# A change to a kernel

A Trainium2 kernel in raw Bass. Each change is traced through the code before it is run; then its result is given, and at the end why.

## The inputs

From the reference program:

~~~python
D_MODEL = 1024
BATCH = 1
SEQ = 256
DEPTH = 1
MEM_LEN = 256
MEM_HEADS = 4
MEM_HEAD_DIM = D_MODEL // MEM_HEADS
A_HEADS = 8
A_HEAD_DIM = 64
A_WIDTH = A_HEADS * A_HEAD_DIM
MOBA_BLOCK = 256
MOBA_TOPK = 3
B_HEADS = 4
B_QK_DIM = 64
B_V_DIM = 2 * B_QK_DIM
B_QK_WIDTH = B_HEADS * 2 * B_QK_DIM
B_WIDTH = B_HEADS * B_V_DIM
MIX_WIDTH = A_WIDTH + B_WIDTH
IN_WIDTH = 3 * A_WIDTH + 2 * B_QK_WIDTH + B_WIDTH
IN_SPLITS = [A_WIDTH, 2 * A_WIDTH, 3 * A_WIDTH, 3 * A_WIDTH + B_QK_WIDTH, 3 * A_WIDTH + 2 * B_QK_WIDTH]
N_ATT_HEADS = A_HEADS + B_HEADS
REL_BUCKETS = 32
REL_MAX_DIST = 128
D_FF = -(-8 * D_MODEL // (3 * 256)) * 256
Q_BLOCK = 128
EPS = 1e-6
NEG_INF = -1e30
DEPTH_2 = 2
HEAD_DIM = 64
ATTN_Q_HEADS = 8
ATTN_KV_HEADS = 2
ATTN_GROUP = ATTN_Q_HEADS // ATTN_KV_HEADS
WINDOW = 128
ATTN_BLOCK = 128
ROPE_THETA = 10000.0
ATTN_WIDTH = ATTN_Q_HEADS * HEAD_DIM
KV_WIDTH = ATTN_KV_HEADS * HEAD_DIM
CONV_WIDTH = D_MODEL // 2
SHORT_CONV_K = 3
GLA_HEADS = 4
def setup_inputs(seed=0):
    out = dict(first_inputs(seed))
    for name, value in second_inputs(seed + 1).items():
        if name != "x":
            out[name + "_2"] = value
    return out
def setup_inputs(seed=0):
    import zlib
    import numpy as np
    out = dict(_drawn_inputs(seed))
    spreads = {}
    factors = {'moba_out_g': 3.037,
     'diff_subln_g': 3.437,
     'cross_norm_g': 8.0,
     'mem_norm_g': 8.0,
     'ffn_norm_g': 3.022,
     'ffn_conv_b_2': 3.083,
     'ple_norm_2': 5.677,
     'hy_q_norm_2': 8.0,
     'hy_k_norm_2': 8.0,
     'gla_gate_bias_2': 2.961,
     'gla_o_norm_2': 3.019,
     'hy_sinks_2': 6.493}
    for name, (base, spread) in spreads.items():
        noise = np.random.default_rng([zlib.crc32(name.encode()), seed]).standard_normal(out[name].shape)
        drawn = base * np.exp(spread * noise) if base else spread * noise
        out[name] = __import__('jax').numpy.asarray(drawn.astype(out[name].dtype))
    for name, factor in factors.items():
        out[name] = (out[name] * factor).astype(out[name].dtype)
    return out
~~~

## The kernel

This version passes the check below. Parts that the changes do not touch are left out, as marked.

~~~python
from contextlib import ExitStack
import math
import numpy as np
import concourse.bass as bass
from concourse import mybir
F32 = mybir.dt.float32
F32R = mybir.dt.float32r
I32 = mybir.dt.int32
U8 = mybir.dt.uint8
ALU = mybir.AluOpType
ACT = mybir.ActivationFunctionType
AX_X = mybir.AxisListType.X
P = 128
T = 256
TT = T // P
DM = 1024
KT = DM // P
FF = 2816
FT = FF // P
U = 3
# ... lines 21 to 31 left out
C_IDENT, C_ONES, C_HALF, C_ROT, C_SWAP, C_WIN, C_FREQ = 0, 128, 256, 384, 512, 640, 896
# ... lines 33 to 50 left out
W_IN_Q = 6
FIRST, COUNT, FIRST_OUT = {}, {}, {}
# ... lines 53 to 60 left out
        self.engine, self.taken, self.sent = engine, {}, {}
        self.per_turn = {}
    def next(self, sem, events=1):
        self.taken[sem] = self.taken.get(sem, 0) + events
        return self.taken[sem]
    def one(self, sem):
        self.sent[sem] = self.sent.get(sem, 0) + 1
        return 1
# ... lines 69 to 97 left out
def program(nc, io, out):
    with ExitStack() as stack:
        place = {"at": (nc.sbuf_base + 31) // 32 * 32}
        def at(name, offset, shape, dtype=F32):
            return nc.alloc_sbuf_tensor_at(name, [P] + shape, dtype, offset=offset)
# ... lines 103 to 113 left out
        A, B = (a_hi, a_lo), (b_hi, b_lo)
        sq = sb("sq", [2, 2 * T])
        sq_sum = sb("sq_sum", [2 * T])
        mean_sq = sb("mean_sq", [2 * T])
        rough = sb("rough", [2 * T])
        newton = sb("newton", [2 * T])
        rstd = sb("rstd", [T])
        rstd_mem = sb("rstd_mem", [T])
        rstd_tok = sb("rstd_tok", [TT])
        rstd_mem_tok = sb("rstd_mem_tok", [TT])
# ... lines 124 to 130 left out
        both_g = sb("both_g", [KT])
# ... lines 132 to 139 left out
        ones = const[:, C_ONES:C_ONES + P]
# ... lines 141 to 145 left out
        H = place["at"]
        H_SIZE = 52 * 1024
        TR = H + H_SIZE
        assert TR + 20 * 1024 <= nc.sbuf_usable_end, (TR + 20 * 1024, nc.sbuf_usable_end)
        KB = 1024
        qkv = at("qkv", H, [20, T])
# ... lines 152 to 164 left out
        mem_t = at("mem_t", H + 44 * KB, [KT, T])
        q_mem = at("q_mem", H + 24 * KB, [KT, T])
# ... lines 167 to 174 stand in the diff
        gate_act = at("gate_act", TR + 6 * KB, [U, T])
# ... lines 176 to 215 left out
        gla_wlr = at("gla_wlr", TR + 16 * KB, [KT, 16])
        gla_up = at("gla_up", TR + 17 * KB, [512])
        gla_wlr_hi = at("gla_wlr_hi", TR + 16 * KB + 512, [KT, 16], F32R)
        gla_wlr_lo = at("gla_wlr_lo", TR + 19 * KB, [KT, 16], F32R)
        G = [stack.enter_context(nc.psum_tensor(f"g{i}", [P, 512], F32)) for i in range(U)]
        D = [stack.enter_context(nc.psum_tensor(f"d{i}", [P, 512], F32)) for i in range(5)]
        STAT = 4
        bias_dram = nc.dram_tensor("bias_dram", (SKEW, ATT_HEADS * N_DIST), F32, kind="Internal").ap()
        def sem(name):
            return stack.enter_context(nc.semaphore(name))
        loaded = [sem(f"loaded{i}") for i in range(U)]
        hi_done, lo_done = sem("hi_done"), sem("lo_done")
        first_half_loaded, first_half_hi, first_half_lo = sem("first_half_loaded"), sem("first_half_hi"), sem("first_half_lo")
        chunk_done, evicted = sem("chunk_done"), sem("evicted")
        full_dve, full_act = sem("full_dve"), sem("full_act")
# ... lines 231 to 237 stand in the diff
        lam_dots_done, lam_exp_done = sem("lam_dots_done"), sem("lam_exp_done")
        gate_done, act_done, tap_done, conv_done = sem("gate_done"), sem("act_done"), sem("tap_done"), sem("conv_done")
        hid_done, hid_hi_done, hid_split = sem("hid_done"), sem("hid_hi_done"), sem("hid_split")
        p_hi_done, p_split = sem("p_hi_done"), sem("p_split")
        angles_done, rope_done, qk_gained, qk_rotated, sink_done = (
            sem(s) for s in ("angles_done", "rope_done", "qk_gained", "qk_rotated", "sink_done"))
        lr_hi_done, lr_split, o_squared = sem("lr_hi_done"), sem("lr_split"), sem("o_squared")
        lr_ready, logit_done, soft_done, decay_done, expo_done, level_ready, gla_scores_done, silu_done = (
            sem(s) for s in ("lr_ready", "logit_done", "soft_done", "decay_done", "expo_done", "level_ready",
                             "gla_scores_done", "silu_done"))
        got_x = [sem(f"got_x{i}") for i in range(KT // 2)]
        got_const, got_par, got_conv, got_mem, got_bias, got_small, got_rope, got_p, got_gla = (sem(s) for s in (
            "got_const", "got_par", "got_conv", "got_mem", "got_bias", "got_small", "got_rope", "got_p", "got_gla"))
        bias_stored, masked_row, out_stored = sem("bias_stored"), sem("masked_row"), sem("out_stored")
        cleared = sem("cleared")
        act_own, dve_own, pool_own = sem("act_own"), sem("dve_own"), sem("pool_own")
# ... lines 254 to 264 left out
        def flat(ap):
            return ap.rearrange("p a t -> p (a t)")
# ... lines 267 to 270 left out
        def pair_at(ap, j):
            return as_tiles(flat(ap)[:, bass.ds(j * 2 * T, 2 * T)])
# ... lines 273 to 275 left out
            return range(b % 2 + 4 * (b // 2), 4 * (b // 2) + (4 if t else 8), 2)
# ... lines 277 to 282 stand in the diff
            count = Counts(sp)
# ... lines 284 to 332 left out
        def _(pe):
# ... lines 334 to 336 left out
            def acquire(b):
                if b in free_at:
                    pe.wait_ge(*free_at[b])
            def fill(b, last, full, drained):
                if last is not None:
                    last.then_inc(full, 1)
                due[drained] = due.get(drained, 0) + 1
                free_at[b] = (drained, due[drained])
                return free_at[b]
            def mm(out, lhsT, rhs, start=True, stop=True):
                return pe.matmul(out, lhsT, rhs, start=start, stop=stop, skip_group_check=True)
            def turn(out, src, n=P):
                return pe.transpose(out, src, ident[0:n, 0:n])
            def chunk(name, j, jm, moving, fresh=False):
                c, n = j + FIRST[name], j + FIRST_OUT[name]
                slot, bank = (FIRST[name] + jm) % U, G[(FIRST_OUT[name] + jm) % U]
                halves = isinstance(c, int) and c == 0
                if halves:
                    pe.wait_ge(first_half_lo, 1)
                else:
                    pe.wait_ge(lo_done, c + 1)
                if reused(n):
                    pe.wait_ge(evicted, n - (U - 1))
                for k in range(KT):
                    if halves and k == KT // 2:
                        pe.wait_ge(lo_done, 1)
                    if fresh:
                        pe.wait_ge(x_split, count.next(x_split))
                    for f in range(2):
                        cols = slice(k * 2 * P + f * P, k * 2 * P + (f + 1) * P)
                        to = bank[:, f * T:(f + 1) * T]
                        mm(to, w_hi[:, slot, cols], moving[0][:, k, :], k == 0 and f == 0, False)
                        mm(to, w_hi[:, slot, cols], moving[1][:, k, :], False, False)
                        last = mm(to, w_lo[:, slot, cols], moving[0][:, k, :], False, k == KT - 1)
                last.then_inc(chunk_done, 1)
            def chunk_tokens(name, j, jm, x_parts):
                c, n = j + FIRST[name], j + FIRST_OUT[name]
                slot, bank = (FIRST[name] + jm) % U, G[(FIRST_OUT[name] + jm) % U]
# ... lines 375 to 384 left out
            def turn_scale(scale, evictions):
                pe.wait_ge(evicted, evictions)
                acquire(STAT)
                for t in range(TT):
                    last = turn(D[STAT][:, t * P:(t + 1) * P], scale[:, t * P:(t + 1) * P])
                fill(STAT, last, full_dve, drained_dve)
            def chunk_k(name, j, jm, moving, k0):
                c, slot = j + FIRST[name], (FIRST[name] + jm) % U
                first = isinstance(j, int) and j == 0
# ... lines 394 to 396 left out
                for h, f in order:
# ... lines 398 to 405 left out
                    if final and h == 1 and f in (1, 3, 5) and name[:4] == "down":
                        fill(f // 2, last, full_dve, x_ready)
# ... lines 408 to 423 stand in the diff
                if j < 4:
# ... lines 425 to 442 stand in the diff
                    acquire(b)
# ... lines 444 to 447 left out
            def weigh_values(heads, values, place_of, per_bank, probs, probs_t):
                turned = {}
                for step in range(heads + 1):
# ... lines 451 to 456 left out
                    if step >= 1:
# ... lines 458 to 465 left out
                        if h % per_bank == per_bank - 1:
                            fill(b, last, full_act, drained_act)
            def half_place(h):
                return D[2 + h // 4][(h % 2) * 64:(h % 2) * 64 + 64, (h // 2 % 2) * T:(h // 2 % 2 + 1) * T]
# ... lines 470 to 481 stand in the diff
            pe.wait_ge(sq_for_pe, count.next(sq_for_pe, 2))
            acquire(STAT)
# ... lines 484 to 541 left out
            def ffn(layer, moving):
                outputs(f"up{layer}", moving)
                def body(j, jm):
                    pe.wait_ge(hid_split, count.next(hid_split, 2))
                    chunk_k(f"down{layer}", j, jm, (hid_hi, hid_lo), j * 2)
                count.each(COUNT[f"down{layer}"], body)
# ... lines 548 to 555 stand in the diff
                acquire(i)
# ... lines 557 to 597 left out
            def gla_chunk(j):
                if 4 <= j < 8:
                    chunk_tokens("gla_in", j, j % U, A)
# ... lines 601 to 607 stand in the diff
                mm(D[0][0:16, 0:T], gla_wlr_hi[:, k, :], A[0][:, k, :], k == 0, False)
# ... lines 609 to 614 stand in the diff
                acquire(b)
# ... lines 616 to 676 left out
        def _(act):
            count = Counts(act)
            count.per_turn = {s: 16 for s in loaded}
            def fn(out, in_, func=ACT.Copy, **kw):
                return act.activation(out, in_, func, **kw)
# ... lines 682 to 688 left out
            def ahead(name, j, jm):
                split_hi(j + (FIRST[name] + AHEAD), (FIRST[name] + jm + AHEAD) % U)
# ... lines 691 to 694 left out
            def hi_parts(moving, first, src, gains=None):
                for f in range(len(src)):
                    scale = {} if gains is None else {"scale": gains[f]}
                    fn(moving[0][:, first + f, :], src[f], **scale).then_inc(x_hi_done, 1)
# ... lines 699 to 708 stand in the diff
                    for f in range(2):
                        last = fn(to[:, f * T:(f + 1) * T], src[:, 2 * i + f, :], ACT.Square, scale=pcol(gain, 2 * i + f))
                last.then_inc(sq_done, 1)
            def prep(ready, moving, gain, g0=0):
# ... lines 713 to 718 stand in the diff
                act.wait_ge(mean_done, count.next(mean_done))
                fn(r[:, 0:width], m[:, 0:width], ACT.Abs_reciprocal_sqrt).then_inc(rough_done, 1)
# ... lines 721 to 747 left out
            for i in range(KT // 2):
                act.wait_ge(got_x[i], 16)
                hi_parts(A, 2 * i, [x[:, 2 * i + f, :] for f in range(2)], [pcol("mix_norm_g", 2 * i + f) for f in range(2)])
                if i == 0:
                    act.wait_ge(first_half_loaded, 16)
                    fn(w_hi[:, 0, 0:CHUNK // 2], raw[:, 0, 0:CHUNK // 2]).then_inc(first_half_hi, 1)
                if i == 1:
                    act.wait_ge(loaded[0], count.next(loaded[0], 16))
# ... lines 756 to 779 stand in the diff
            rough_rstd()
# ... lines 781 to 793 left out
            for b in range(2):
                act.wait_ge(mixed_ready, count.next(mixed_ready))
# ... lines 796 to 805 stand in the diff
# ... lines 806 to 813 left out
            def hidden_hi(j, jm, ring):
                act.wait_ge(hid_done, count.next(hid_done))
                fn(tile_at(hid_hi, j), ring[:, jm % U, :]).then_inc(hid_hi_done, 1)
            def down(layer, first=0):
# ... lines 818 to 826 stand in the diff
                    hidden_hi(j - 1, jm + 2, hid)
            loop(FT, gated_body, 3, ACT.Silu)
            hidden_hi(FT - 1, (FT - 1) % U, hid)
            down(0)
# ... lines 831 to 842 stand in the diff
            hy_ahead(2)
            for i in range(3):
                act.wait_ge(evicted, out_count("hy_in", i))
# ... lines 846 to 868 left out
            def conv_ffn(layer, moving, ple_moving):
# ... lines 870 to 872 left out
                def gelu(j, jm):
                    act.wait_ge(conv_done, count.next(conv_done))
# ... lines 875 to 883 stand in the diff
# ... lines 884 to 900 left out
                for j in range(COUNT[f"gate{layer}"]):
                    if j == 0:
                        ahead(f"gate{layer}", 0, 0)
                        rough_rstd()
                    act.wait_ge(evicted, out_count(f"gate{layer}", j))
# ... lines 906 to 911 stand in the diff
                ahead(f"gate{layer}", 3, 0)
            conv_ffn(1, A, B)
            def gla_ahead(j):
                ahead("gla_in", j, j % U)
            def decays(i):
# ... lines 917 to 924 stand in the diff
            gla_ahead(2)
            act.wait_ge(logit_done, count.next(logit_done))
            fn(flat(gla_e), flat(gla_e), ACT.Exp).then_inc(act_own, count.one(act_own))
# ... lines 928 to 959 left out
        def _(dve):
# ... lines 961 to 963 left out
            def add(out, a, b):
                return dve.tensor_tensor(out, a, b, ALU.add)
            def sub(out, a, b):
                return dve.tensor_tensor(out, a, b, ALU.subtract)
            def fused(out, a, scalar, b, op0, op1):
                return dve.scalar_tensor_tensor(out, a, scalar, b, op0, op1)
# ... lines 970 to 975 left out
            def ahead(name, j, jm):
                split_lo(j + (FIRST[name] + AHEAD), (FIRST[name] + jm + AHEAD) % U)
# ... lines 978 to 988 left out
            def prep_pair(moving, gain, g0, src, i):
                lo_parts(moving, 2 * i, [src[:, 2 * i + f, :] for f in range(2)], [pcol(gain, g0 + 2 * i + f) for f in range(2)])
            def prep(moving, gain, g0=0, src=x):
                for i in range(KT // 2):
                    prep_pair(moving, gain, g0, src, i)
# ... lines 994 to 996 left out
            def refine(to, width=T, m=mean_sq, r=rough):
# ... lines 998 to 1004 left out
                fused(to[:, 0:width], n, 1.5, r, ALU.add, ALU.mult).then_inc(dve_own, count.one(dve_own))
                dve.wait_ge(dve_own, count.sent[dve_own])
# ... lines 1007 to 1012 stand in the diff
                    ahead(name, j, jm)
            def negate_max(s, t, cols, maps=8):
                dve.tensor_reduce(row_max[:, t, 0:maps], s[:, :, cols], AX_X, ALU.max).then_inc(dve_own, count.one(dve_own))
                dve.wait_ge(dve_own, count.sent[dve_own])
                dve.tensor_scalar(neg_max[:, t, 0:maps], row_max[:, t, 0:maps], -1.0, None, ALU.mult).then_inc(max_done, 1)
            def normalise(s, t, cols, width):
                return mul(s[:, :, cols], s[:, :, cols], along(row_rec[:, t, :], width))
            def residual(name, moving, gain, g0=0):
# ... lines 1021 to 1029 stand in the diff
                dve.wait_ge(got_x[i], 16)
                prep_pair(A, "mix_norm_g", 0, x, i)
                if i == 0:
                    dve.wait_ge(first_half_hi, 1)
                    half = slice(0, CHUNK // 2)
                    sub(w_lo[:, 0, half], raw[:, 0, half], w_hi[:, 0, half].bitcast(F32)).then_inc(first_half_lo, 1)
# ... lines 1036 to 1041 stand in the diff
                    ahead(name, j, j % U)
            def turned_scale(to):
                dve.wait_ge(full_dve, count.next(full_dve))
                dve.tensor_copy(to[:], D[STAT][:, 0:T:P]).then_inc(drained_dve, count.one(drained_dve))
# ... lines 1046 to 1056 stand in the diff
                    dve.wait_ge(got_small, count.next(got_small, 16 * 4))
                    mul(lam_mul[:], lam_in[:, 0::2, :], lam_in[:, 1::2, :]).then_inc(dve_own, count.one(dve_own))
                    dve.wait_ge(dve_own, count.sent[dve_own])
                    dve.tensor_reduce(lam_dot[:], lam_mul[:], AX_X, ALU.add).then_inc(lam_dots_done, 1)
                    dve.tensor_scalar(subln_g[:], pcol("diff_subln_g"), 1.0 - LAMBDA_INIT, None, ALU.mult).then_inc(dve_own, count.one(dve_own))
                if j == 2:
                    dve.wait_ge(lam_exp_done, count.next(lam_exp_done))
                    fused(neg_lam[:], lam_exp[:, 1:2], LAMBDA_INIT, lam_exp[:, 0:1], ALU.subtract, ALU.subtract).then_inc(dve_own, count.one(dve_own))
                if j == 2:
                    turned_scale(rstd_tok)
# ... lines 1067 to 1075 stand in the diff
                        maps = maps_of(b, t)
                        dve.wait_ge(full_dve, count.next(full_dve))
                        fused(s[:, maps.start:maps.stop:2, cols], as_tiles(D[b][:], (t + 1) * P), QK_SCALE,
                                        bias(maps, slice(0 if t else P, 2 * P)), ALU.mult, ALU.add).then_inc(drained_dve, count.one(drained_dve))
# ... lines 1080 to 1089 left out
            first_chunk(W_IN_Q)
# ... lines 1091 to 1103 stand in the diff
            evict_tokens("w_in", 10, v_tok[:, :, 4 * P:6 * P], rstd_tok, split=False)
# ... lines 1105 to 1127 left out
            dve.wait_ge(mixed_ready, count.sent[mixed_ready])
# ... lines 1129 to 1138 stand in the diff
            dve.wait_ge(drained_dve, count.sent[drained_dve])
# ... lines 1140 to 1150 left out
            residual("w_co", B, "ffn_norm_g")
            def hidden_lo(j, jm, ring):
# ... lines 1153 to 1159 stand in the diff
                    if between and isinstance(j, int) and j < 2:
                        between(j)
                count.each(COUNT[name] - first - 1, body)
                for b in range(4):
                    if b < 3:
                        dve.wait_ge(full_dve, count.next(full_dve))
                    else:
# ... lines 1167 to 1173 stand in the diff
                c2 = float(np.round((two_pi - c1) * 2.0 ** 21) * 2.0 ** -21)
# ... lines 1175 to 1197 left out
            def gated_hid(j, jm):
                dve.wait_ge(act_done, count.next(act_done))
                dve.wait_ge(evicted, j + (FIRST_OUT["up0"] + 1))
                mul(hid[:, jm % U, :], gate_act[:, jm % U, :], up_z[:, jm % U, :]).then_inc(hid_done, count.one(hid_done))
# ... lines 1202 to 1208 stand in the diff
                if not early or j >= 1:
# ... lines 1210 to 1231 stand in the diff
            dve.tensor_scalar(mean_sq[:, 0:T], mean_sq[:, 0:T], EPS, None, ALU.add).then_inc(mean_done, count.one(mean_done))
            refine(rstd_mem)
            mul(rstd_mem[:], rstd_mem[:], rstd[:]).then_inc(dve_own, count.one(dve_own))
            dve.wait_ge(dve_own, count.sent[dve_own])
            tiles_of = (slice(0, 2), slice(2, 4), slice(4, 5))
            for i in range(3):
                hy_evict(i, split=i == 2)
                dve.wait_ge(evicted, count.sent[evicted])
                for f in range(tiles_of[i].start, tiles_of[i].stop):
                    gain = pcol("hy_k_norm_2" if f == 4 else "hy_q_norm_2")
# ... lines 1242 to 1293 left out
            for tap in range(3):
                for f in range(4):
                    w = pcol("hy_conv_w_2", tap * 4 + f)
                    src = hy_conv_in[:, f, tap:tap + T]
# ... lines 1298 to 1316 left out
            def conv_ffn(layer, ple_moving):
# ... lines 1318 to 1338 left out
                    mul(conv_hid[:, jm % U, :], conv_gelu[:, jm % U, :], conv_out[:, jm % U, 1, :]).then_inc(hid_done, count.one(hid_done))
# ... lines 1340 to 1346 stand in the diff
                    if not early or j >= 3:
# ... lines 1348 to 1354 stand in the diff
                m = FT % U
                conv_hidden(FT - 2, m + 1)
# ... lines 1357 to 1359 left out
                conv_hidden(FT - 1, m + 2)
                hidden_lo(FT - 2, m + 1, conv_hid)
# ... lines 1362 to 1370 stand in the diff
                    dve.wait_ge(act_done, count.next(act_done))
# ... lines 1372 to 1374 left out
                    add(pair, pair, m).then_inc(x_gated, count.one(x_gated))
                for j in range(COUNT[gate]):
                    if j == 0:
                        ahead(gate, 0, 0)
# ... lines 1379 to 1390 stand in the diff
                    token_norm()
# ... lines 1392 to 1398 stand in the diff
                    evict("gla_in", j, j % U, gla[:, 2 * j:2 * j + 2, :], split=split)
            sums = flat(gla_g)
# ... lines 1401 to 1431 left out
            def keep_level(i):
                dve.wait_ge(drained_dve, count.sent[drained_dve])
                for t in range(TT):
                    dve.wait_ge(full_dve, count.next(full_dve))
                    to, keep, found = gla_s[:, t, :, :], over(level_mask[:, i, :], 4), as_tiles(D[(2 * i + t) % 4][:], P)
                    if i > 0:
                        n = LEVELS[i - 1]
                        to = to.rearrange("p h (b x t) -> p h b x t", x=2, t=n)[:, :, :, 1, :]
# ... lines 1440 to 1447 stand in the diff
            gla_evict(1)
            dve.tensor_copy(flat(level_mask), level_mask_f[:]).then_inc(dve_own, count.one(dve_own))
            for b in range(2):
                dve.wait_ge(full_dve, count.next(full_dve))
# ... lines 1452 to 1488 left out
            def gate_head(h):
# ... lines 1490 to 1492 left out
                gate = gla[:, 16 + 2 * h:18 + 2 * h, :]
# ... lines 1494 to 1523 left out
            residual("gla_out", A, "ffn_norm_2", KT)
            conv_ffn(2, B)
# ... lines 1526 to 1559 stand in the diff
    c[i, C_IDENT + i] = 1.0
# ... lines 1561 to 1587 left out
        both = np.stack([gate.reshape(KT, P, FT, P), up.reshape(KT, P, FT, P)], axis=3)
# ... lines 1589 to 1627 left out
~~~

## The check

Each version is built for the chip and then run in the instruction-level simulator with its race detector on. The run must end, and the outputs must be finite and agree with the reference within bounds. A version can fail by a data race, a semaphore race, a deadlock, NaN or inf, wrong values, a read of memory that it has not written, or a refusal by the build. The simulator fills memory that was never written with NaN and refuses most reads of bytes that still belong to an earlier tile.

## Change 1, to the kernel above

~~~diff
--- before.py
+++ after.py
@@ -167,8 +167,7 @@
         C = (at("c_hi", H + 32 * KB, [KT, T], F32R), at("c_lo", H + 44 * KB, [KT, T], F32R))
         scores_mem = at("scores_mem", H + 32 * KB, [8, T])
         hid_hi = at("hid_hi", H, [FT, T], F32R)
-        gain_sq = at("gain_sq", H + 44 * KB, [2, 2 * T])
-        gain_sq_sum = at("gain_sq_sum", H + 48 * KB, [2 * T])
+        gain_sq = at("gain_sq", H + 44 * KB, [4, 2 * T])
         hid_lo = at("hid_lo", H + 22 * KB, [FT, T], F32R)
         gate_z = at("gate_z", TR, [U, T])
         up_z = at("up_z", TR + 3 * KB, [U, T])
@@ -231,7 +230,7 @@
         drained_dve, drained_act = sem("drained_dve"), sem("drained_act")
         x_ready, x_gated = sem("x_ready"), sem("x_gated")
         x_hi_done, x_split = sem("x_hi_done"), sem("x_split")
-        sq_done, sq_added, sq_total, sq_for_pe = sem("sq_done"), sem("sq_added"), sem("sq_total"), sem("sq_for_pe")
+        sq_done, sq_total, sq_for_pe = sem("sq_done"), sem("sq_total"), sem("sq_for_pe")
         mean_done, rough_done = sem("mean_done"), sem("rough_done")
         max_done, exp_done, probs_done = sem("max_done"), sem("exp_done"), sem("probs_done")
         mixed_ready = sem("mixed_ready")
@@ -277,6 +276,8 @@
         restart = flat(gla_w[0])
         def head_squares(b):
             return sq[:, b, :] if b < 2 else flat(gla_w[1])[:, (b - 2) * 2 * T:(b - 1) * 2 * T]
+        SQUARES = [sq_sum[:], sq[:, 0, :], sq[:, 1, :], newton[:]]
+        GAIN_SQUARES = [gain_sq[:, i, :] for i in range(KT // 2)]
         block = stack.enter_context(nc.Block())
         @block.sync
         def _(sp):
@@ -408,16 +409,15 @@
                 last.then_inc(chunk_done, 1)
                 if final and name[:4] == "down":
                     fill(3, None, None, x_ready)
-            def norm_sum(sums=sq_sum):
+            def norm_sum(squares=SQUARES, bank=STAT):
                 pe.wait_ge(sq_total, count.next(sq_total))
-                acquire(STAT)
-                mm(D[STAT][:, 0:T], ones, sums[:, 0:T], True, False)
-                fill(STAT, mm(D[STAT][:, 0:T], ones, sums[:, T:2 * T], False, True), full_dve, mean_done)
+                acquire(bank)
+                fill(bank, mm(D[bank][:, 0:T], ones, squares[0][:, 0:T]), full_dve, mean_done)
             def outputs(name, moving):
                 def body(j, jm):
-                    fresh = isinstance(j, int) and j == 0
-                    chunk(name, j, jm, moving, fresh)
-                    if fresh:
+                    early = isinstance(j, int)
+                    chunk(name, j, jm, moving, fresh=early and j == 0)
+                    if early and j == 1:
                         norm_sum()
                 count.each(COUNT[name], body)
             for j in range(W_IN_Q):
@@ -425,18 +425,15 @@
                     chunk("w_in", j, j % U, A, fresh=j == 0)
                 else:
                     chunk_tokens("w_in", j, j % U, A)
-                if j == 0:
+                if j == 1:
                     pe.wait_ge(got_const, 16)
                     norm_sum()
-                if j == 1:
                     pe.wait_ge(got_small, count.next(got_small, 16 * 4))
                     pe.wait_ge(masked_row, count.next(masked_row))
                     by_distance = mm(D[0][0:ATT_HEADS, 0:N_DIST], table[0:N_BUCKETS + 1, :], onehot[0:N_BUCKETS + 1, :])
                     fill(0, by_distance, full_act, drained_act)
                 if j == 2:
                     turn_scale(rstd, 1)
-                if j == 4:
-                    norm_sum()
             def score_tiles(q, key, q0, t):
                 keys = (t + 1) * P
                 for b in range(4 if t else 2):
@@ -470,12 +467,13 @@
             def whole_place(h):
                 return D[2 + h // 2][:, (h % 2) * T:(h % 2 + 1) * T]
             chunk("w_in", W_IN_Q, W_IN_Q % U, A)
+            norm_sum()
             pe.wait_ge(evicted, W_IN_Q)
             score_tiles(qkv, lambda m: qkv[:, 4 + m // 2, :], 0, 1)
             score_tiles(qkv, lambda m: qkv[:, 4 + m // 2, :], 0, 0)
-            turn_scale(rstd_mem, W_IN_Q + 1)
             for j in (7, 8):
                 chunk("w_in", j, j % U, A)
+            turn_scale(rstd_mem, W_IN_Q + 2)
             pe.wait_ge(probs_done, count.next(probs_done))
             weigh_values(8, lambda t, h: v_tok[:, t, h * 64:(h + 1) * 64], half_place, 4, scores, probs_t)
             chunk("w_in", 9, 0, A)
@@ -548,8 +546,9 @@
             ffn(0, B)
             for j in range(4):
                 chunk("hy_in", j, j % U, A, fresh=j == 0)
-                if j < 2:
-                    norm_sum((sq_sum, gain_sq_sum)[j])
+                if j == 1:
+                    norm_sum()
+                    norm_sum(GAIN_SQUARES, 2)
             tiles_of = (2, 2, 1)
             for i in range(3):
                 pe.wait_ge(sq_for_pe, count.next(sq_for_pe))
@@ -601,7 +600,6 @@
                 else:
                     chunk("gla_in", j, j % U, A, fresh=j == 0)
             gla_chunk(0)
-            norm_sum()
             pe.wait_ge(lr_split, count.next(lr_split))
             acquire(0)
             for k in range(KT):
@@ -609,6 +607,7 @@
                 mm(D[0][0:16, 0:T], gla_wlr_hi[:, k, :], A[1][:, k, :], False, False)
                 last = mm(D[0][0:16, 0:T], gla_wlr_lo[:, k, :], A[0][:, k, :], False, k == KT - 1)
             fill(0, last, full_dve, lr_ready)
+            norm_sum()
             gla_chunk(1)
             pe.wait_ge(lr_ready, count.next(lr_ready))
             for b in (1, 2):
@@ -699,10 +698,8 @@
             def prep_pair(moving, gain, g0, src, i):
                 hi_parts(moving, 2 * i, [src[:, 2 * i + f, :] for f in range(2)], [pcol(gain, g0 + 2 * i + f) for f in range(2)])
                 squares(i, src)
-            def squares(i, src, sums=sq_sum, ring=sq, gain=None):
-                if i == 3:
-                    act.wait_ge(sq_added, count.next(sq_added, 2) - 1)
-                to = sums[:] if i == 0 else ring[:, i % 2, :]
+            def squares(i, src, to=SQUARES, gain=None):
+                to = to[i]
                 if gain is None:
                     last = fn(to, flat(src[:, 2 * i:2 * i + 2, :]), ACT.Square)
                 else:
@@ -713,6 +710,10 @@
                 for i in range(KT // 2):
                     act.wait_ge(ready, count.next(ready))
                     prep_pair(moving, gain, g0, x, i)
+            def opening(name):
+                ahead(name, 0, 0)
+                ahead(name, 1, 1)
+                rough_rstd()
             def rough_rstd(width=T, m=mean_sq, r=rough, preload=True):
                 if preload:
                     act.preload_act_table(ACT.Abs_reciprocal_sqrt)
@@ -756,24 +757,24 @@
                     fn(w_hi[:, 0, CHUNK // 2:CHUNK], raw[:, 0, CHUNK // 2:CHUNK]).then_inc(hi_done, 1)
                 squares(i, x)
             split_hi(1, 1)
-            for j in range(W_IN_Q):
-                ahead("w_in", j, j % U)
-                if j == 0:
-                    rough_rstd()
+            opening("w_in")
+            for j in range(1, W_IN_Q):
+                if j > 1:
+                    ahead("w_in", j, j % U)
                 if j == 1:
                     from_bank(bias_rows[0:ATT_HEADS, :], D[0][0:ATT_HEADS, 0:N_DIST])
                     act.wait_ge(lam_dots_done, count.next(lam_dots_done))
                     fn(lam_exp[:], lam_dot[:], ACT.Exp).then_inc(lam_exp_done, 1)
                 if j == 3:
                     act.wait_ge(got_mem, 16)
+                    act.wait_ge(evicted, 1)
                     for i in range(KT // 2):
                         prep_pair(B, "mem_norm_g", 0, mem_t, i)
-                if j == 4:
-                    rough_rstd()
             ahead("w_in", W_IN_Q, W_IN_Q % U)
             exps(scores, 1, 8, slice(P, 3 * P))
             exps(scores, 0, 8, slice(0, P))
             ahead("w_in", 7, 1)
+            rough_rstd()
             weigh_values(8, 4, probs_t, att_a, square_of(att_a))
             ahead("w_in", 8, 2)
             ahead("w_in", 9, 0)
@@ -796,10 +797,9 @@
                 hi_parts(A, 4 + 2 * b, [att_b[:, 2 * b + f, :] for f in range(2)], [subln_g[:, 0:1]] * 2)
             ahead("w_ck", 3, 0)
             residual("w_out", C, "cross_norm_g")
-            for j in range(COUNT["w_cq"]):
+            opening("w_cq")
+            for j in range(2, COUNT["w_cq"]):
                 ahead("w_cq", j, j % U)
-                if j == 0:
-                    rough_rstd()
             exps(scores_mem, 0, 8, slice(0, T))
             for j in range(COUNT["w_cv"]):
                 ahead("w_cv", j, j % U)
@@ -818,9 +818,11 @@
                 name = f"down{layer}"
                 loop(COUNT[name] - first, lambda j, jm: ahead(name, j + first, jm + first))
             def gated_body(j, jm):
-                ahead("up0", j, jm)
-                if isinstance(j, int) and j == 0:
-                    rough_rstd()
+                early = isinstance(j, int)
+                if early and j == 0:
+                    opening("up0")
+                elif not early or j > 1:
+                    ahead("up0", j, jm)
                 act.wait_ge(gate_done, count.next(gate_done))
                 fn(gate_act[:, jm, :], gate_z[:, jm, :], ACT.Silu).then_inc(act_done, 1)
                 if not isinstance(j, int) or j >= 1:
@@ -831,12 +833,10 @@
             act.wait_ge(angles_done, 1)
             prep(x_ready, A, both_g)
             for i in range(KT // 2):
-                squares(i, x, gain_sq_sum, gain_sq, "final_norm_g")
+                squares(i, x, GAIN_SQUARES, "final_norm_g")
             def hy_ahead(j):
                 ahead("hy_in", j, j % U)
-            hy_ahead(0)
-            rough_rstd()
-            hy_ahead(1)
+            opening("hy_in")
             rough_rstd()
             fn(sin_t[:], rope_r[:, 0, :], ACT.Sin)
             fn(cos_t[:], rope_r[:, 1, :], ACT.Sin).then_inc(rope_done, 1)
@@ -875,9 +875,10 @@
                     fn(conv_gelu[:, jm % U, :], conv_out[:, jm % U, 0, :], ACT.Gelu).then_inc(act_done, 1)
                 def body(j, jm):
                     early = isinstance(j, int)
-                    ahead(name, j, jm)
                     if early and j == 0:
-                        rough_rstd()
+                        opening(name)
+                    elif not early or j > 1:
+                        ahead(name, j, jm)
                     act.wait_ge(evicted, out_count(name, j))
                     for f in range(2):
                         last = fn(conv_out[:, jm, f, :], conv_in[:, jm, f, 2:2 + T], ACT.Identity,
@@ -906,6 +907,9 @@
                     fn(flat(ple_sig[:, j % 2, :, :]), flat(ple_z[:, j % 2, :, :]), ACT.Sigmoid).then_inc(act_done, 1)
                     if 0 < j < 3:
                         ahead(f"gate{layer}", j, j % U)
+                    if layer == 1 and j == 1:
+                        act.wait_ge(got_gla, count.next(got_gla, 16 * 3))
+                        fn(flat(gla_wlr_hi), flat(gla_wlr)).then_inc(lr_hi_done, 1)
                     if layer == 1:
                         act.wait_ge(x_gated, count.next(x_gated))
                         prep_pair(A, "mix_norm_2", KT, x, j)
@@ -917,8 +921,6 @@
                 act.wait_ge(decay_done, count.next(decay_done))
                 e = flat((gla_e, gla_z)[i % 2])
                 fn(e, e, ACT.Exp, scale=1.0 / 16.0).then_inc(expo_done, 1)
-            act.wait_ge(got_gla, count.next(got_gla, 16 * 3))
-            fn(flat(gla_wlr_hi), flat(gla_wlr)).then_inc(lr_hi_done, 1)
             gla_ahead(0)
             rough_rstd()
             gla_ahead(1)
@@ -1007,6 +1009,20 @@
             def token_norm(to=rstd):
                 mean(STAT, DM)
                 refine(to)
+            def add_squares(first, last, squares=SQUARES):
+                for i in range(first, last):
+                    dve.wait_ge(sq_done, count.next(sq_done))
+                    if i > 1:
+                        dve.wait_ge(dve_own, count.sent[dve_own])
+                    if i > 0:
+                        add(squares[0], squares[0], squares[i]).then_inc(dve_own, count.one(dve_own))
+            def halve_squares(squares=SQUARES):
+                dve.wait_ge(dve_own, count.sent[dve_own])
+                add(squares[0][:, 0:T], squares[0][:, 0:T], squares[0][:, T:2 * T]).then_inc(sq_total, 1)
+            def opening(name):
+                ahead(name, 0, 0)
+                ahead(name, 1, 1)
+                token_norm()
             def evict(name, j, jm, to, scale=rstd, split=True):
                 mul(to, bank_of(name, j, jm), over(scale[:], 2)).then_inc(evicted, count.one(evicted))
                 if split:
@@ -1021,9 +1037,11 @@
                 for j in range(COUNT[name]):
                     pair = x[:, 2 * j:2 * j + 2, :]
                     add(pair, pair, bank_of(name, j, j % U)).then_inc(evicted, count.one(evicted))
-                    ahead(name, j, j % U)
                     dve.wait_ge(evicted, count.sent[evicted])
                     prep_pair(moving, gain, g0, x, j)
+                    ahead(name, j, j % U)
+                    add_squares(j, j + 1)
+                halve_squares()
             TILE0, TILE1 = slice(0, P), slice(P, 3 * P)
             dve.wait_ge(got_par, 16)
             for i in range(KT // 2):
@@ -1036,6 +1054,8 @@
                 if i == 1:
                     split_lo(0, 0, CHUNK // 2)
             split_lo(1, 1)
+            add_squares(0, KT // 2)
+            halve_squares()
             def evict_tokens(name, j, to, scale, split=True):
                 mul(to, bank_of(name, j, j % U), along(scale[:], 2 * P)).then_inc(evicted, count.one(evicted))
                 if split:
@@ -1046,11 +1066,11 @@
                 dve.wait_ge(drained_dve, count.sent[drained_dve])
             def first_chunk(j):
                 if j == 0:
-                    token_norm()
+                    opening("w_in")
                 if j in (4, 5):
                     evict_tokens("w_in", j, v_tok[:, :, (j - 4) * 2 * P:(j - 3) * 2 * P], rstd_tok)
                 else:
-                    evict("w_in", j, j % U, pair_at(qkv, j))
+                    evict("w_in", j, j % U, pair_at(qkv, j), split=j > 1)
             for j in range(W_IN_Q):
                 first_chunk(j)
                 if j == 1:
@@ -1067,9 +1087,12 @@
                 if j == 3:
                     dve.wait_ge(got_mem, 16)
                     dve.wait_ge(bias_stored, 16)
-                if j == 4:
-                    prep(B, "mem_norm_g", src=mem_t)
-                    token_norm(rstd_mem)
+                if j in (3, 4):
+                    for i in range(2):
+                        prep_pair(B, "mem_norm_g", 0, mem_t, 2 * (j - 3) + i)
+                if j == 5:
+                    add_squares(0, KT // 2)
+                    halve_squares()
             def score_tiles(s, bias):
                 for t, cols in ((1, TILE1), (0, TILE0)):
                     for b in range(4 if t else 2):
@@ -1091,13 +1114,15 @@
             dve.wait_ge(got_bias, 16 * P // SKEW)
             for t, cols in score_tiles(scores, lambda maps, c: bias_tab[:, maps.start:maps.stop:2, c]):
                 negate_max(scores, t, cols)
-            turned_scale(rstd_mem_tok)
             reciprocals(1)
             normalise(scores, 1, TILE1, 2 * P).then_inc(dve_own, count.one(dve_own))
             reciprocals(0)
             normalise(scores, 0, TILE0, P).then_inc(probs_done, 1)
-            for j in (7, 8, 9):
-                first_chunk(j)
+            token_norm(rstd_mem)
+            first_chunk(7)
+            first_chunk(8)
+            turned_scale(rstd_mem_tok)
+            first_chunk(9)
             mean(STAT, 4 * P)
             for t, cols in score_tiles(scores, lambda maps, c: bias_tab[:, 8 + maps.start // 2:8 + maps.stop // 2, c]):
                 negate_max(scores, t, cols)
@@ -1129,10 +1154,9 @@
             lo_parts(A, 4, [att_b[:, f, :] for f in range(4)], [subln_g[:, 0:1]] * 4)
             mem_keys(3)
             residual("w_out", C, "cross_norm_g")
+            opening("w_cq")
             for j in range(COUNT["w_cq"]):
-                if j == 0:
-                    token_norm()
-                evict("w_cq", j, j % U, pair_at(q_mem, j))
+                evict("w_cq", j, j % U, pair_at(q_mem, j), split=j > 1)
             for b in range(4):
                 dve.wait_ge(full_dve, count.next(full_dve))
                 dve.tensor_scalar(scores_mem[:, 2 * b:2 * b + 2, :], as_tiles(D[b][:]), 0.0625, None, ALU.mult).then_inc(drained_dve, count.one(drained_dve))
@@ -1153,7 +1177,7 @@
                 dve.wait_ge(hid_hi_done, count.next(hid_hi_done))
                 dve.wait_ge(hid_done, count.sent[hid_done])
                 sub(tile_at(hid_lo, j), ring[:, jm % U, :], tile_at(hid_hi, j).bitcast(F32)).then_inc(hid_split, 1)
-            def down(layer, between=None, first=0):
+            def down(layer, moving, gain, g0=0, between=None, first=0):
                 name = f"down{layer}"
                 def body(j, jm):
                     ahead(name, j + first, jm + first)
@@ -1167,7 +1191,13 @@
                         dve.wait_ge(chunk_done, FIRST[name] + COUNT[name])
                     pair = x[:, 2 * b:2 * b + 2, :]
                     add(pair, pair, as_tiles(D[b][:])).then_inc(x_ready, count.one(x_ready))
+                    if b > 0:
+                        prep_pair(moving, gain, g0, x, b - 1)
                 dve.wait_ge(x_ready, count.sent[x_ready])
+                prep_pair(moving, gain, g0, x, 3)
+                ahead(name, COUNT[name] - 1, (COUNT[name] - 1) % U)
+                add_squares(0, KT // 2)
+                halve_squares()
             def rope_angles(i):
                 two_pi, magic = 2.0 * math.pi, 1.5 * 2.0 ** 23
                 c1 = 6.28125
@@ -1202,7 +1232,7 @@
             def gated_body(j, jm):
                 early = isinstance(j, int)
                 if early and j == 0:
-                    token_norm()
+                    opening("up0")
                 z = bank_of("up0", j, jm)
                 mul(gate_z[:, jm, :], z[:, 0, :], rstd[:]).then_inc(gate_done, 1)
                 mul(up_z[:, jm, :], z[:, 1, :], rstd[:]).then_inc(evicted, count.one(evicted))
@@ -1210,22 +1240,23 @@
                     gated_hid(j - 1, jm + 2)
                 if not early or j >= 2:
                     hidden_lo(j - 2, jm + 1, hid)
-                ahead("up0", j, jm)
+                if not early or j > 1:
+                    ahead("up0", j, jm)
             count.each(FT, gated_body)
             gated_hid(FT - 1, (FT - 1) % U)
             hidden_lo(FT - 2, (FT - 2) % U, hid)
             hidden_lo(FT - 1, (FT - 1) % U, hid)
-            down(0, rope_angles)
-            prep(A, both_g)
-            ahead("down0", FT // 2 - 1, (FT // 2 - 1) % U)
+            down(0, A, both_g, 0, rope_angles)
             def hy_evict(j, split=True):
                 evict("hy_in", j, j % U, hy[:, 2 * j:2 * j + 2, :], scale=rstd_mem, split=split)
             dve.memset(hy_conv_in[:, :, 0:2], 0.0).then_inc(dve_own, count.one(dve_own))
             ahead("hy_in", 0, 0)
+            add_squares(0, KT // 2, GAIN_SQUARES)
+            halve_squares(GAIN_SQUARES)
+            ahead("hy_in", 1, 1)
             token_norm()
-            ahead("hy_in", 1, 1)
             dve.wait_ge(full_dve, count.next(full_dve))
-            fused(mean_sq[:, 0:T], D[STAT][:, 0:T], 1.0 / DM, rstd[:], ALU.mult, ALU.mult).then_inc(dve_own, count.one(dve_own))
+            fused(mean_sq[:, 0:T], D[2][:, 0:T], 1.0 / DM, rstd[:], ALU.mult, ALU.mult).then_inc(dve_own, count.one(dve_own))
             dve.wait_ge(dve_own, count.sent[dve_own])
             mul(mean_sq[:, 0:T], mean_sq[:, 0:T], rstd[:]).then_inc(dve_own, count.one(dve_own))
             dve.wait_ge(dve_own, count.sent[dve_own])
@@ -1340,7 +1371,7 @@
                 def body(j, jm):
                     early = isinstance(j, int)
                     if early and j == 0:
-                        token_norm()
+                        opening(name)
                     mul(conv_in[:, jm, :, 2:2 + T], bank_of(name, j, jm), over(rstd[:], 2)).then_inc(evicted, count.one(evicted))
                     if not early or j >= 2:
                         conv_hidden(j - 2, jm + 1)
@@ -1348,7 +1379,8 @@
                         hidden_lo(j - 3, jm, conv_hid)
                     if not early or j >= 1:
                         taps(j - 1, jm + 2)
-                    ahead(name, j, jm)
+                    if not early or j > 1:
+                        ahead(name, j, jm)
                 dve.memset(conv_in[:, :, :, 0:2], 0.0).then_inc(dve_own, count.one(dve_own))
                 dve.wait_ge(got_conv, 16)
                 count.each(FT, body, 4)
@@ -1362,9 +1394,7 @@
                 hidden_lo(FT - 1, m + 2, conv_hid)
                 dve.wait_ge(p_hi_done, count.next(p_hi_done))
                 sub(flat(p_lo), flat(p_in), flat(p_hi).bitcast(F32)).then_inc(p_split, 1)
-                down(layer, first=1)
-                ahead(f"down{layer}", FT // 2 - 1, (FT // 2 - 1) % U)
-                prep(ple_moving, "ple_norm_2", (layer - 1) * KT)
+                down(layer, ple_moving, "ple_norm_2", (layer - 1) * KT, first=1)
                 gate = f"gate{layer}"
                 ahead(f"proj{layer}", 0, 0)
                 def finish(j):
@@ -1379,12 +1409,18 @@
                         token_norm()
                     evict(gate, j, j % U, ple_z[:, j % 2, :, :], split=False)
                     finish(j)
-                    if 0 < j < 3:
-                        ahead(gate, j, j % U)
                     if layer == 1:
                         dve.wait_ge(x_gated, count.sent[x_gated])
                         prep_pair(A, "mix_norm_2", KT, x, j)
-                ahead(gate, 3, 0)
+                    if layer == 1 and j == 1:
+                        dve.wait_ge(lr_hi_done, count.next(lr_hi_done))
+                        sub(flat(gla_wlr_lo), flat(gla_wlr), flat(gla_wlr_hi).bitcast(F32)).then_inc(lr_split, 1)
+                    if j > 0:
+                        ahead(gate, j, j % U)
+                    if layer == 1:
+                        add_squares(j, j + 1)
+                if layer == 1:
+                    halve_squares()
             conv_ffn(1, B)
             def gla_evict(j, split=True):
                 if j == 0:
@@ -1392,7 +1428,8 @@
                 if j < 2:
                     fused(gla[:, 2 * j:2 * j + 2, :], bank_of("gla_in", j, j % U), float(P) ** -0.5, over(rstd[:], 2),
                                     ALU.mult, ALU.mult).then_inc(evicted, count.one(evicted))
-                    ahead("gla_in", j, j % U)
+                    if j == 1:
+                        ahead("gla_in", j, j % U)
                 elif 4 <= j < 8:
                     evict_tokens("gla_in", j, gla_v[:, :, (j - 4) * 2 * P:(j - 3) * 2 * P], rstd_tok)
                 else:
@@ -1440,8 +1477,7 @@
                         keep = right_halves(level_mask[:, i, :], n).unsqueeze(1).broadcast_to([P, 4, P // (2 * n), n])
                         found = D[(2 * i + t) % 4][:, 0:2 * P].rearrange("p (h b t) -> p h b t", h=4, t=n)
                     dve.copy_predicated(to, keep, found).then_inc(drained_dve, count.one(drained_dve))
-            dve.wait_ge(lr_hi_done, count.next(lr_hi_done))
-            sub(flat(gla_wlr_lo), flat(gla_wlr), flat(gla_wlr_hi).bitcast(F32)).then_inc(lr_split, 1)
+            ahead("gla_in", 0, 0)
             gla_evict(0)
             dve.wait_ge(full_dve, count.next(full_dve))
             mul(gla_lr[0:16, :], D[0][0:16, 0:T], rstd[0:16, :]).then_inc(lr_ready, 1)
@@ -1526,34 +1562,13 @@
         @block.gpsimd
         def _(pool):
             count = Counts(pool)
-            def add_squares(i, sums=sq_sum, ring=sq):
-                pool.wait_ge(sq_done, count.next(sq_done))
-                if i == 0:
-                    return
-                if i > 1:
-                    pool.wait_ge(sq_added, count.sent[sq_added])
-                total = pool.tensor_tensor(sums[:], sums[:], ring[:, i % 2, :], ALU.add)
-                if i == 3:
-                    total.then_inc(sq_total, 1)
-                else:
-                    total.then_inc(sq_added, count.one(sq_added))
-            def all_squares(sums=sq_sum, ring=sq):
-                for i in range(KT // 2):
-                    add_squares(i, sums, ring)
             pool.memset(table[N_BUCKETS:N_BUCKETS + 1, :], MASKED).then_inc(masked_row, count.one(masked_row))
             pool.wait_ge(masked_row, count.sent[masked_row])
-            for _ in ("mix_norm_g", "mem_norm_g", "cross_norm_g", "ffn_norm_g", "mix_norm_2"):
-                all_squares()
-            all_squares(gain_sq_sum, gain_sq)
-            all_squares()
-            all_squares()
-            all_squares()
+            pool.wait_ge(x_gated, 1)
             pool.memset(gla_s[:], 0.0)
             pool.memset(restart, 1.0).then_inc(pool_own, 1)
             pool.wait_ge(pool_own, 1)
             pool.memset(restart[:, 0::64], 0.0).then_inc(cleared, 1)
-            all_squares()
-            all_squares()
 def constants():
     c = np.zeros((P, N_CONST), np.float32)
     i = np.arange(P)
~~~

### Trace

1. Hunks in order.
- Buffers: `gain_sq` grows to `[4, 2*T]` at H+44 KB and `gain_sq_sum` goes.
- Semaphores: `sq_added` goes.
- Lists: `SQUARES` = sq_sum, sq[0], sq[1], newton; `GAIN_SQUARES` = four rows of gain_sq.
- PE `norm_sum`: one matmul over T columns, bank selectable, reports on `full_dve`, drained by `mean_done`.
- PE `outputs`: norm moves after chunk 1.
- PE w_in: first norm after chunk 1; the memory norm moves from j==4 to after chunk 6, before `score_tiles`; `turn_scale(rstd_mem, 8)` goes after chunks 7 and 8.
- PE hy_in: both norms after chunk 1, banks STAT and 2.
- PE gla_in: norm moves behind the low-rank product in D[0].
- ACT: `squares` loses its wait; `opening` runs ahead 0, ahead 1, rough_rstd; memory prep waits `evicted` 1; `gla_wlr_hi` moves into gate j==1.
- DVE: `add_squares`, `halve_squares`, `opening`; memory token_norm moves behind the scores; `down` interleaves prep; gla low-rank split moves.
- Pool: square sums go; memsets wait `x_gated` 1.

2. Space of gain_sq. 4 * 512 * 4 = 8192 bytes, from H+44 KB to H+52 KB, which is exactly H_SIZE. hid_lo ends at H+22 KB+22 KB = H+44 KB. The new part is H+50 to H+52 KB; whatever else may live there is in left-out lines 176 to 215. Not decided here.

3. First norm. DVE runs `add_squares(0, 4)`. Trip 0 only waits sq_done 1; trip 1 adds sq[0]; trips 2 and 3 wait dve_own before touching squares[0] again. `halve_squares` waits dve_own and then increments sq_total to 1. The in-place add of two halves reads T:2T and writes 0:T with identical start for its first input, so no shifted overlap exists. The matmul operands `ones` and `squares[0][:, 0:T]` are SBUF fp32 and the output is 256 fp32 columns, inside one bank.

4. Does the first opening deadlock? With ahead distance 2, `ahead 0` splits chunk 2 into slot 2 and `ahead 1` splits chunk 3 into slot 0, which needs chunk 0 finished. PE runs chunks 0 and 1 before waiting on sq_total, and sq_total is produced before DVE enters opening. Chunk 2 needs no eviction. Then `evict(..., split=j > 1)` skips ahead for 0 and 1, and ACT uses `if j > 1`. Each chunk is split once on each engine. Closed.

5. newton as the fourth square: can ACT overwrite it while refine uses it? For memory, `act.wait_ge(evicted, 1)` follows the eviction that multiplies by rstd, after refine's own dve_own wait. It also follows the first norm's read of sq_sum. Closed by that wait.

6. Order of `full_dve`. PE increments it in program order through `fill`; DVE consumes it by `count.next(full_dve)`. Early in the kernel:
- PE: norm after chunk 1 gives 1. `by_distance` uses full_act, so it adds nothing. `turn_scale(rstd, 1)` at j==2 gives 2.
- DVE: `token_norm` in opening takes 1, and `turned_scale(rstd_tok)` at j==2 takes 2, which starts with `dve.wait_ge(full_dve, count.next(full_dve))`.
Both sides agree at 2. The body of `mean` is left out, but the passing order pairs one norm fill with one token_norm take.

7. Next stretch on PE:
~~~
chunk("w_in", W_IN_Q, ...)
norm_sum()
pe.wait_ge(evicted, W_IN_Q)
score_tiles(..., 0, 1)
score_tiles(..., 0, 0)
~~~
`norm_sum` ends in `fill(bank, mm(...), full_dve, mean_done)`, so full_dve becomes 3 with D[4] ready. The score banks are then filled: t=1 gives four (D[0] to D[3], values 4 to 7) and t=0 gives two (D[0], D[1], values 8 and 9). The inner matmul and fill lines are left out, but the consumer of these banks waits on full_dve, so this is their counter.

8. Same stretch on DVE. After the j loop and `first_chunk(W_IN_Q)` comes `dve.wait_ge(got_bias, ...)`, then the score loop. Its first trip is `dve.wait_ge(full_dve, count.next(full_dve))`, which asks for 3, followed by `fused(s[...], as_tiles(D[b][:], ...)` on D[0]. The value 3 is produced by norm_sum, before the first score matmul. Does anything else order D[0]? got_bias is a load of the bias table. `first_chunk(6)` needs chunk 6 only, which also precedes the scores. PE waits on evicted 6, which orders DVE before PE, not the reverse. No line orders the D[0] score matmuls before the DVE read.

9. Following trips: DVE waits 4 and reads D[1], which PE announces with 5; waits 5 and reads D[2], announced by 6; waits 6 and reads D[3], announced by 7. For t=0, it waits 7 and reads D[0], announced by 8; waits 8 and reads D[1], announced by 9. Every read is one fill early. `token_norm(rstd_mem)` then takes 9, when D[4] has long been ready. The totals match; the pairing is shifted. In the removed code the norm came at j==4 on both engines, ahead of the scores on both, so the pairing held.

10. Is program order a substitute? DVE and PE are separate queues. The Trainium skill's PSUM page says a TensorE write and a VectorE read of one bank and quadrant need a semaphore guard, otherwise a collision can arise and the reader can get wrong data. The early drained_dve increment also lets PE reacquire D[0] on a read that was never tied to its first fill. The suspicion stands as a fault.

11. Low-rank place. PE now does `fill(0, last, full_dve, lr_ready)` and then `norm_sum()`. DVE still does `gla_evict(0)` and afterwards `dve.wait_ge(full_dve, ...)` before `D[0][0:16, 0:T]`. The line under `if j == 0:` in gla_evict is left out; if it is the token_norm, it takes the low-rank increment and reads D[4] early. A second likely swap, much later.

12. hy_in: PE fills STAT, then bank 2. DVE does token_norm, then a wait and a read of D[2]. Order agrees. `down`: DVE's prep of pair b-1 rests on x_hi_done, which ACT raises only after x_ready for that pair, so x is written. Pool's memsets of gla_s and restart now wait `x_gated` 1; whether their memory is then free depends on left-out placements.

13. Ranking: the fault at the first attention scores is met first and holds on every schedule, as no chain of waits links the score matmul into D[b] to its DVE read. Timing may still let the values come out right, because the split in `first_chunk(6)` delays DVE, but the ordering is absent, and the race detector looks for exactly that. Semaphore counts match overall, and a hang is not expected. The forecast is a data race on PSUM bank D[0] between PE score matmuls and the DVE scaling read.

Verdict before the run: it fails with a data race (chance of passing: 4 in 100).

### Result

The version failed with a data race.

~~~text
PsumBankConflict: PSUM bank conflict (core 0): DVE READ(d0) and the earlier PE WRITE(d0) both use PSUM bank 3, partitions 0-31, and nothing orders them: the earlier instruction is PE instruction #343 and engine DVE is only synchronized with PE instructions through #341.
Prior Instruction I-806 :  PE Matmult out=[dt.float32@d0_set+256:[[512, 128], [1, 256]]] in=[dt.float32@qkv_81_set+1280:[[5120, 64], [1, 256]], dt.float32@qkv_81_set+384:[[5120, 64], [1, 128]]] start_tensor_calc=True stop_tensor_calc=True tile_size=(64, 128) tile_position=(0, 0)  update:S[full_dve]++1
Current Instruction I-8705 : DVE TensorScalarPtr wait:S[full_dve]>=3 out=[dt.float32@scores_83_set+128:[[3072, 128], [768, 2], [1, 256]]] in=[dt.float32@d0_set:[[512, 128], [1, 512]], 0.125, dt.float32@bias_tab_88_set:[[3072, 128], [512, 2], [1, 256]]] op0=AluOpType.mult reverse0=False op1=AluOpType.add reverse1=False apply_transpose=False is_tensor_scalar_addr=False is_scalar_tensor_tensor=True is_tensor_tensor_scan=False negate_second_output=False  update:S[drained_dve]++1
~~~

## Trying a fix

Steps 8 and 9 found it: DVE's `full_dve` >= 3 is met by the norm, PE #341, before PE #343 writes `d0`. Moving PE's norm behind both `score_tiles` matches DVE and ACT. Step 11's swap is confirmed: `gla_evict(0)` runs printed `token_norm()`; the low-rank wait must precede it.

~~~diff
--- before.py
+++ after.py
@@ -468,8 +468,8 @@
                 return D[2 + h // 2][:, (h % 2) * T:(h % 2 + 1) * T]
             chunk("w_in", W_IN_Q, W_IN_Q % U, A)
-            norm_sum()
             pe.wait_ge(evicted, W_IN_Q)
             score_tiles(qkv, lambda m: qkv[:, 4 + m // 2, :], 0, 1)
             score_tiles(qkv, lambda m: qkv[:, 4 + m // 2, :], 0, 0)
+            norm_sum()
             for j in (7, 8):
                 chunk("w_in", j, j % U, A)
@@ -1479,6 +1479,6 @@
                     dve.copy_predicated(to, keep, found).then_inc(drained_dve, count.one(drained_dve))
             ahead("gla_in", 0, 0)
+            dve.wait_ge(full_dve, count.next(full_dve))
             gla_evict(0)
-            dve.wait_ge(full_dve, count.next(full_dve))
             mul(gla_lr[0:16, :], D[0][0:16, 0:T], rstd[0:16, :]).then_inc(lr_ready, 1)
             gla_evict(1)
~~~

Scores now take `full_dve` 3 to 8, the memory norm 9 and `turn_scale` 10 on both engines. In the last layer the low-rank fill precedes the norm on both, and `lr_ready` still follows the D[0] read. No new wait cycle shows, since `lr_split` is raised earlier in the gate loop. The remaining risk is in left-out placements: `gain_sq`, the earlier low-rank split and the Pool memsets after `x_gated` 1. A pass is more likely than not. Chance of passing: 70 in 100.

The patched version passed the check.

The run confirms that the patched version passes the simulator's check; it was not run on a chip. The patch cures the score fault by matching both orders. What it gives up is the norm's place ahead of PE's wait on `evicted` 6. The message does not name #341, but the printed order does: #343 is the second half of the first score bank, and the norm's fill is the third increment of `full_dve` and the last before the scores. No run tested the low-rank hunk alone.

## Why change 1 failed

One counter, `full_dve`, announces several PSUM banks, so PE must fill in the order in which DVE takes, unless another wait orders the read after its fill. A wait orders only what the increments that meet it cover; this rule is from the code and the message. Before the change, the memory norm at `j == 4` on both sides protected the scores.

The low-rank product had the same inversion: `norm_sum()` moved behind `fill(0, last, full_dve, lr_ready)`, while the printed `token_norm()` under `if j == 0:` still took its increment first. Before the change, both engines had the norm first.

A chip could be harmed: nothing makes DVE wait for the fill of the score bank that it reads, and the Trainium skill's PSUM page reports wrong read data and an error when the two engines meet in one bank and quadrant. The chip case is not run.

The trace in hindsight. The trace's forecast was right, and steps 7 to 9 decided it.

Step 7 infers the counter from left-out fill lines; the message's `update:S[full_dve]++1` settles that. Step 11 calls the line under `if j == 0:` in `gla_evict` left out, but it is printed and reads `token_norm()`. The suspicion therefore follows from the code, though no run shows that fault. Step 2 is wrong to place whatever else lives in H+50 to H+52 KB in lines 176 to 215: the printed `mem_t` and `c_lo` both span H+44 to H+52 KB, and lines 152 to 164 are left out too. Steps 2 and 12 left open H+50 to H+52 KB and the memory that Pool clears; the patched version's pass raises no objection to either in the simulator.

To carry over. When a change moves a producer that shares one counting semaphore with other PSUM fills, number the increments on PE and the waits on DVE side by side, because equal totals do not show that each wait meets its own bank.
